# Start-up phase of the hybrid mLSTM/short-conv kernel: gate-row loading, scheduling and buffering of the first v projections, and the lifetime of the start weight pool

A Trainium2 kernel in Tile, reviewed for correctness before it was run.

## The reference

~~~python
import jax, jax.numpy as jnp
from jax import lax
import numpy as np
D_MODEL = 1024
BATCH = 1
SEQ = 2048
DEPTH = 1
D_MIX = 2 * D_MODEL
D_MLSTM = D_MIX // 2
N_MLSTM_HEADS = 4
DV_HEAD = D_MLSTM // N_MLSTM_HEADS
DQK_HEAD = DV_HEAD // 2
D_QK = N_MLSTM_HEADS * DQK_HEAD
D_CONV = D_MIX - D_MLSTM
N_CONV_GROUPS = 16
CONV_WIDTH = 3
CHUNK = 64
EPS = 1e-6
SPLIT_SIZES = (D_QK, D_QK, D_MLSTM, D_MLSTM, D_MLSTM, N_MLSTM_HEADS, N_MLSTM_HEADS,
               D_CONV, D_CONV, D_CONV, D_CONV)
IN_COLS = 2 * D_QK + 3 * D_MLSTM + 2 * N_MLSTM_HEADS + 4 * D_CONV
kernel_name = "hymba_mlstm_shortconv_hybrid"
def _split_points():
    pts = []
    acc = 0
    for s in SPLIT_SIZES[:-1]:
        acc += s
        pts.append(acc)
    return tuple(pts)
def rms_norm(x, g):
    xf = x.astype(jnp.float32)
    y = xf * lax.rsqrt(jnp.mean(xf * xf, axis=-1, keepdims=True) + EPS)
    return (y * g.astype(jnp.float32)).astype(x.dtype)
def group_rms_norm(x, g, n_groups, out_dtype):
    shp = x.shape
    xf = x.astype(jnp.float32).reshape(shp[:-1] + (n_groups, shp[-1] // n_groups))
    xf = xf * lax.rsqrt(jnp.mean(xf * xf, axis=-1, keepdims=True) + EPS)
    return (xf.reshape(shp) * g.astype(jnp.float32)).astype(out_dtype)
def mlstm_chunkwise(q, k, v, log_i, log_f):
    B_, H_, S_, dk = q.shape
    dv = v.shape[-1]
    nc = S_ // CHUNK
    def to_chunks(t):
        t = t.reshape((B_, H_, nc, CHUNK) + t.shape[3:])
        return jnp.moveaxis(t, 2, 0)
    qc = to_chunks(q.astype(jnp.float32))
    kc = to_chunks(k.astype(jnp.float32))
    vc = to_chunks(v.astype(jnp.float32))
    lic = to_chunks(log_i)
    bc = lax.cumsum(to_chunks(log_f), axis=3)
    causal = jnp.tril(jnp.ones((CHUNK, CHUNK), dtype=bool))
    def step(carry, xs):
        C, n, m = carry
        qx, kx, vx, li, b = xs
        D = b[..., :, None] - b[..., None, :] + li[..., None, :]
        D = jnp.where(causal, D, -jnp.inf)
        inter = b + m[..., None]
        m_comb = jnp.maximum(inter, jnp.max(D, axis=-1))
        Dw = jnp.exp(D - m_comb[..., None])
        inter_w = jnp.exp(inter - m_comb)
        s = jnp.einsum('bhtd,bhsd->bhts', qx, kx) * Dw
        num = (jnp.einsum('bhts,bhsv->bhtv', s, vx)
               + inter_w[..., None] * jnp.einsum('bhtd,bhdv->bhtv', qx, C))
        den = jnp.sum(s, axis=-1) + inter_w * jnp.einsum('bhtd,bhd->bht', qx, n)
        h = num / jnp.maximum(jnp.abs(den), jnp.exp(-m_comb))[..., None]
        bL = b[..., -1]
        a = bL[..., None] - b + li
        m_new = jnp.maximum(bL + m, jnp.max(a, axis=-1))
        decay = jnp.exp(bL + m - m_new)
        w = jnp.exp(a - m_new[..., None])
        kw = kx * w[..., None]
        C_new = decay[..., None, None] * C + jnp.einsum('bhsd,bhsv->bhdv', kw, vx)
        n_new = decay[..., None] * n + jnp.sum(kw, axis=2)
        return (C_new, n_new, m_new), h
    init = (jnp.zeros((B_, H_, dk, dv), jnp.float32),
            jnp.zeros((B_, H_, dk), jnp.float32),
            jnp.zeros((B_, H_), jnp.float32))
    _, hs = lax.scan(step, init, (qc, kc, vc, lic, bc))
    return jnp.moveaxis(hs, 0, 2).reshape(B_, H_, S_, dv)
def causal_depthwise_conv(u, w):
    S_ = u.shape[1]
    up = jnp.pad(u, ((0, 0), (CONV_WIDTH - 1, 0), (0, 0)))
    y = w[0] * up[:, 0:S_]
    for j in range(1, CONV_WIDTH):
        y = y + w[j] * up[:, j:j + S_]
    return y
def hybrid_layer(x, g_pre, g_post, w_in, b_i, b_f, g_head, conv_w, g_conv, w_out):
    B_, S_, _ = x.shape
    h = rms_norm(x, g_pre)
    proj = jnp.einsum('bsd,de->bse', h, w_in)
    q, k, v, o, z_m, i_pre, f_pre, u, gate_b, gate_c, z_c = jnp.split(
        proj, _split_points(), axis=-1)
    def heads(t, dh):
        return t.reshape(B_, S_, N_MLSTM_HEADS, dh).transpose(0, 2, 1, 3)
    qh = heads(q, DQK_HEAD) * (DQK_HEAD ** -0.5)
    kh = heads(k, DQK_HEAD)
    vh = heads(v, DV_HEAD)
    log_i = (i_pre.astype(jnp.float32) + b_i.astype(jnp.float32)).transpose(0, 2, 1)
    log_f = jax.nn.log_sigmoid(
        f_pre.astype(jnp.float32) + b_f.astype(jnp.float32)).transpose(0, 2, 1)
    hm = mlstm_chunkwise(qh, kh, vh, log_i, log_f)
    hm = hm.transpose(0, 2, 1, 3).reshape(B_, S_, D_MLSTM)
    hm = group_rms_norm(hm, g_head, N_MLSTM_HEADS, x.dtype)
    y_m = jax.nn.silu(z_m) * jax.nn.sigmoid(o) * hm
    conv = causal_depthwise_conv(gate_c * u, conv_w)
    y_c = jax.nn.silu(z_c) * group_rms_norm(gate_b * conv, g_conv, N_CONV_GROUPS, x.dtype)
    mix = jnp.concatenate([y_m, y_c], axis=-1)
    out = jnp.einsum('bse,ed->bsd', mix, w_out)
    return x + rms_norm(out, g_post)
def setup_inputs(seed: int = 0) -> dict:
    key = jax.random.key(seed)
    ks = jax.random.split(key, 11)
    x = jax.random.normal(ks[0], (BATCH, SEQ, D_MODEL), jnp.float32)
    norm_pre = 1.0 + 0.02 * jax.random.normal(ks[1], (DEPTH, D_MODEL), jnp.float32)
    norm_post = 1.0 + 0.02 * jax.random.normal(ks[2], (DEPTH, D_MODEL), jnp.float32)
    w_in = jax.random.normal(ks[3], (DEPTH, D_MODEL, IN_COLS), jnp.float32) * (D_MODEL ** -0.5)
    b_igate = 0.1 * jax.random.normal(ks[4], (DEPTH, N_MLSTM_HEADS), jnp.float32)
    b_fgate = (jnp.linspace(3.0, 6.0, N_MLSTM_HEADS, dtype=jnp.float32)[None, :]
               + 0.1 * jax.random.normal(ks[5], (DEPTH, N_MLSTM_HEADS), jnp.float32))
    head_norm = 1.0 + 0.02 * jax.random.normal(ks[6], (DEPTH, D_MLSTM), jnp.float32)
    conv_w = jax.random.normal(ks[7], (DEPTH, CONV_WIDTH, D_CONV), jnp.float32) * (CONV_WIDTH ** -0.5)
    conv_norm = 1.0 + 0.02 * jax.random.normal(ks[8], (DEPTH, D_CONV), jnp.float32)
    w_out = jax.random.normal(ks[9], (DEPTH, D_MIX, D_MODEL), jnp.float32) * (D_MIX ** -0.5)
    return {"x": x, "norm_pre": norm_pre, "norm_post": norm_post, "w_in": w_in,
            "b_igate": b_igate, "b_fgate": b_fgate, "head_norm": head_norm,
            "conv_w": conv_w, "conv_norm": conv_norm, "w_out": w_out}
def reference(x, norm_pre, norm_post, w_in, b_igate, b_fgate, head_norm, conv_w, conv_norm, w_out):
    for l in range(DEPTH):
        x = hybrid_layer(x, norm_pre[l], norm_post[l], w_in[l], b_igate[l], b_fgate[l],
                         head_norm[l], conv_w[l], conv_norm[l], w_out[l])
    return x
_drawn_inputs = setup_inputs
def setup_inputs(seed=0):
    import zlib
    import numpy as np
    out = dict(_drawn_inputs(seed))
    spreads = {}
    factors = {'norm_post': 11.309, 'b_igate': 64.0, 'head_norm': 34.611, 'conv_norm': 21.082}
    for name, (base, spread) in spreads.items():
        noise = np.random.default_rng([zlib.crc32(name.encode()), seed]).standard_normal(out[name].shape)
        drawn = base * np.exp(spread * noise) if base else spread * noise
        out[name] = __import__('jax').numpy.asarray(drawn.astype(out[name].dtype))
    for name, factor in factors.items():
        out[name] = (out[name] * factor).astype(out[name].dtype)
    return out
~~~

## The kernel before

This version passed the check below.

Parts that the change does not touch are left out, as marked.

~~~python
from collections import defaultdict
from contextlib import ExitStack
import concourse.bass as bass
import concourse.tile as tile
from concourse import mybir
from concourse.masks import make_identity
from concourse._compat import with_exitstack
F32 = mybir.dt.float32
F32R = mybir.dt.float32r
AF = mybir.ActivationFunctionType
ALU = mybir.AluOpType
PSUM = bass.MemoryType.PSUM
DRAM = bass.MemoryType.DRAM
P = 128
SEQ = 2048
DM = 1024
KT = DM // P
KH = KT // 2
NH = 4
DV = 256
HT = 1024
Q = 512
NC = HT // P
EPS = 1e-6
NEG = -1.0e30
VW = DV + 2
NPAIR = 32
NT = SEQ // P
NOUT = NT // 2
NG = NC // 2
SCALE = float(P) ** -0.5
NPROD = 7
NSTART = 2 * NPROD
PAIRS = (
# ... lines 35 to 63 left out
):
    nc = tc.nc
    ENGINES = (nc.tensor.engine, nc.vector.engine, nc.scalar.engine, nc.gpsimd.engine, nc.sync.engine)
    traced = {}
    def in_order(start=False):
        ins = nc.cur_bb.bb.instructions
        n = traced.pop("n", 0)
        for i in ins[n:]:
# ... lines 72 to 74 left out
            if prev is not None and not start:
                tc.add_manual_dep(
# ... lines 77 to 81 left out
    const = ctx.enter_context(tc.tile_pool(name="const", bufs=1))
    dram = ctx.enter_context(tc.tile_pool(name="dram", bufs=1, space=DRAM))
    def scratch(name, shape):
        return [dram.tile(shape, F32, name=f"{name}{i}") for i in range(2)]
    y_scr = scratch("y_scr", [NC, 2, P, 4, P])
    h_scr = scratch("h_scr", [NH, NC, 2, P, P])
    g_scr = dram.tile([8, P, HT], F32, name="g_scr")
    graw_scr = scratch("graw_scr", [4, NH, HT])
    r_scr = dram.tile([HT], F32, name="r_scr")
# ... lines 91 to 95 left out
    rstd_scr = dram.tile([NC, P], F32, name="rstd_scr")
    hop_scr = dram.tile([NPROD, P, KH, Q], F32, name="hop_scr")
    w_scr = dram.tile([NPAIR, 4, P, Q], F32, name="w_scr")
    o_scr = scratch("o_scr", [8, P, HT])
    wo_scr = [dram.tile([NPROD, P, KH, Q], F32, name=f"wo_scr{i}") for i in range(2)]
    c_scr = dram.tile([NT, P, DM], F32, name="c_scr")
    eps = const.tile([P, 1], F32, name="eps")
    nc.vector.memset(eps, EPS)
    tiny = const.tile([P, 1], F32, name="tiny")
    nc.scalar.activation(tiny, eps, AF.Sqrt)
    ident = const.tile([P, P], F32, name="ident")
    make_identity(nc, ident)
    cmask = const.tile([P, P], F32, name="cmask")
# ... lines 109 to 113 left out
    zero = const.tile([P, P], F32, name="zero")
    nc.vector.memset(zero, 0.0)
    ones = const.tile([P, P], F32, name="ones")
    nc.vector.memset(ones, 1.0)
    mhalf = const.tile([P, 16], F32, name="mhalf")
    nc.vector.memset(mhalf, -0.5)
    gh = const.tile([P, KT], F32, name="gh")
    gc = const.tile([P, KT], F32, name="gc")
    gp = const.tile([P, KT], F32, name="gp")
    cw = const.tile([P, KT, 3], F32, name="cw")
    gb = const.tile([P, 2], F32, name="gb")
    halo = const.tile([P, KT, 2], F32, name="halo")
    nc.vector.memset(halo, 0.0)
    mcar = const.tile([NH, 1], F32, name="mcar")
    nc.vector.memset(mcar, 0.0)
    state = [const.tile([P, VW], F32, name=f"state{h}") for h in range(NH)]
    vH = const.tile([P, 2, VW], F32R, name="vH")
    vL = const.tile([P, 2, VW], F32R, name="vL")
# ... lines 132 to 135 left out
    rs = const.tile([P, NC], F32, name="rs")
    rs0 = const.tile([P, NC], F32, name="rs0")
    GW = 100
    wgt = const.tile([P, KT, GW], F32R, name="wgt")
    nc.vector.tensor_copy(wgt.rearrange("p k f -> p (k f)"), zero[:, 0:1].broadcast_to([P, KT * GW]))
    cpool = ctx.enter_context(tc.tile_pool(name="cpool", bufs=1, side="right"))
    wp = ctx.enter_context(tc.tile_pool(name="wp", bufs=5, side="right"))
    tpool = ctx.enter_context(tc.tile_pool(name="tpool", bufs=10))
    hpool = ctx.enter_context(tc.tile_pool(name="hpool", bufs=1, side="right"))
    sm = ctx.enter_context(tc.tile_pool(name="sm", bufs=2))
    rawp = ctx.enter_context(tc.tile_pool(name="rawp", bufs=9))
    pps = ctx.enter_context(tc.tile_pool(name="pps", bufs=4, space=PSUM))
    ps = ctx.enter_context(tc.tile_pool(name="ps", bufs=1, space=PSUM))
    def t5(name, dtype=F32):
        return tpool.tile([P, Q], dtype, tag="t5", name=name)
    def c4(tag, name, shape=None, dtype=F32):
        return cpool.tile(shape or [P, HT], dtype, tag=tag, name=name, bufs=2 if tag == "cv" else 1)
    def hop_tile(j, part, name, dtype=F32R):
        return hpool.tile([P, KH, Q], dtype, tag=f"h{j}{part}", name=name)
# ... lines 155 to 163 left out
    EVAC, WEIGHT, STORE, OTHER = range(4)
    agenda = defaultdict(list)
    clock = [0]
    seq = [0]
    def on(slot, fn, level=OTHER):
        seq[0] += 1
        agenda[max(slot, clock[0])].append((level, seq[0], fn))
    def later(d, fn, level=OTHER):
        on(clock[0] + d, fn, level)
    def store(dst, src, d=1):
        later(d, lambda: nc.sync.dma_start(dst, src), STORE)
    def run_slot():
        while agenda[clock[0]]:
# ... lines 177 to 184 left out
    TWO = [(0, 2 + c, j) for c, j in (
        (0, 0), (1, 0), (0, 3), (1, 3), (0, 1), (0, 2), (1, 1), (0, 4), (1, 2), (0, 5), (1, 4), (0, 6), (1, 5), (1, 6))]
    wseq = TWO + [(hf, n, j) for hf in range(2) for n in range(NPAIR) if hf or n > 3 for j in range(NPROD)]
    wseq += [(hf, n, j) for hf in (2, 3) for n in range(NOUT) for j in range(NPROD)]
    RAW = (0, None, None, 1, None, 3, None)
    SUM = (None, 2, 1, None, 0, None, 3)
# ... lines 191 to 195 left out
    def load_raw(key, src):
        t = rawp.tile([P, Q], F32, tag="raw", name="wraw")
        nc.sync.dma_start(t if len(src.shape) == 2 else t.rearrange("p (e t) -> p e t", t=P), src)
        wraw[key] = t
    def kept(hf, n):
# ... lines 201 to 203 left out
    def w_load(i):
        hf, n, j = wseq[i]
        if kept(hf, n):
            load_raw((hf, n, j), wt[n, RAW[j]] if SUM[j] is None else w_scr[n, SUM[j]])
            return
        for q in ((0,), (2,), (3,), (1,), (), (), ())[j]:
            load_raw((hf, n, q), wt[n, q] if hf < 2 else y_quarter(hf - 2, 2 * n + q // 2, q % 2))
    def w_sum(i):
        hf, n, j = key = wseq[i]
# ... lines 213 to 215 left out
        A = {q: wraw.get((hf, n, q)) for q in range(4)}
        if RAW[j] is not None:
            wsrc[key] = A[RAW[j]]
            return
        if j == 1:
            t = rawp.tile([P, Q], F32, tag="raw", name="s3")
# ... lines 222 to 226 left out
        elif j == 4:
            t = A[2]
        else:
            t = A[1]
            sub(t, A[1], A[0])
# ... lines 232 to 236 left out
    def w_high(i):
        W = wp.tile([P, 2, KH, P], F32R, tag="w", name="w")
# ... lines 239 to 248 left out
    def mm_prod(bank, W, B, start, stop):
        (wH, wL), (bH, bL) = W, B
        for k in range(KH):
            first = start and k == 0
            kw = {} if start else {"skip_group_check": True}
            nc.tensor.matmul(bank, wH[:, k, :], bH[:, k, :], start=first, stop=False, **kw)
            nc.tensor.matmul(bank, wH[:, k, :], bL[:, k, :], start=False, stop=False, **kw)
            nc.tensor.matmul(bank, wL[:, k, :], bH[:, k, :], start=False, stop=stop and k == KH - 1, **kw)
    S = {}
    def seg(qd):
        return slice(Q * qd, Q * qd + Q)
    def in_sbuf(src, psum):
        if not psum:
            return src
        t = t5("cs")
        nc.scalar.copy(t, src)
        return t
    def turned(t, dst):
        def go():
            tr = t5("tr")
            nc.vector.transpose(tr, t)
            tr3 = tr.rearrange("p (c q) -> p c q", q=32)
# ... lines 271 to 281 left out
    def sigmoid(src):
        dst = t5("sg")
        nc.scalar.activation(dst, src, AF.Sigmoid)
        return dst
    def take_oz(hf, e, ch, qd, src, psum):
        if ch == 0:
            S["so", qd] = sigmoid(src)
        else:
            def go():
                S["z", qd] = (src, sigmoid(src))
            later(1, go)
            if hf == 0:
                later(3, lambda: gate_oz(hf, e, qd))
            else:
                later(1, lambda: readout_load(e, qd))
                later(4, lambda: gate_oz(hf, e, qd))
    def readout_load(e, qd):
        t = S["h", qd] = t5("yh")
        h, dv = divmod(e, 2)
        nc.sync.dma_start(
            t.rearrange("p (c t) -> p c t", t=P),
            h_scr[1][h, 4 * qd : 4 * qd + 4, dv].rearrange("c p t -> p c t"))
# ... lines 304 to 311 left out
    def take_uc(hf, j, ch, qd, src, psum):
# ... lines 313 to 316 left out
        elif qd == 0:
# ... lines 318 to 322 left out
            later(1, go)
        else:
            cu = S["cu"]
            nc.vector.tensor_tensor(cu[:, Q + 2 : HT + 2], src, S.pop(("uc", 1)), ALU.mult)
# ... lines 327 to 335 left out
    def take_bb(hf, g, ch, qd, src, psum):
        cv = S["cv", ch]
        if (ch, qd) == (0, 0):
            S["red"] = sm.tile([P, HT // 32], F32, tag="red", name="red", bufs=1)
# ... lines 340 to 342 left out
        def square():
            sq = t5("sq")
            nc.scalar.activation(sq, cv[:, seg(qd)], AF.Square)
            other = S.pop(("sq", qd), None)
            if other is None:
                S["sq", qd] = sq
            else:
                later(1, lambda: group_stat(g, qd, sq, other))
        if psum:
            mult()
        else:
            later(1, mult)
    def group_stat(g, qd, sq, other):
# ... lines 356 to 365 left out
    def group_norm(g, qd, red):
        bc = t5("bc")
        nc.vector.transpose(bc, red[:, :, None].broadcast_to([P, Q // 32, 32]))
        for ch in range(2):
            cv = S["cv", ch][:, seg(qd)]
            j = 2 * g + ch
            nc.vector.scalar_tensor_tensor(cv, cv, gc[:, j : j + 1], bc, ALU.mult, ALU.mult)
    def take_zz(hf, g, ch, qd, src, psum):
# ... lines 374 to 376 left out
        if psum:
            silu()
        else:
            later(1, silu)
    def gate_zz(hf, g, ch, qd, src, sg):
# ... lines 382 to 388 left out
    TAKE = {"qk": take_qk, "v": take_v, "oz": take_oz, "uc": take_uc, "bb": take_bb, "zz": take_zz}
    def part_store(n, ch, qd, src, psum):
        store(c_scr[2 * n + ch][:, seg(qd)], in_sbuf(src, psum))
    def part_load(n, ch, qd):
        S["pc", ch, qd] = t5("pc")
        nc.sync.dma_start(S["pc", ch, qd], c_scr[2 * n + ch][:, seg(qd)])
    def row_take(n, ch, qd, src, psum):
        t = 2 * n + ch
        end = n == NOUT - 1
        o = S["ot", t, qd] = op.tile([P, Q], F32, tag="ot", name="ot", bufs=4)
        nc.vector.tensor_tensor(o, src, S.pop(("pc", ch, qd)), ALU.add)
        full = ("oss", t) in S
        if not full:
            S["oss", t] = op.tile([P, 2], F32, tag="oss", name="oss", bufs=4)
        ss = S["oss", t][:, qd : qd + 1]
        if full != end:
            S["xr", t] = op.tile([P, DM], F32, tag="xr", name="xr")
            nc.sync.dma_start(S["xr", t], x[t * P : (t + 1) * P, :])
        def square():
            nc.scalar.activation(t5("junk"), o, AF.Square, accum_out=ss)
        def scale():
            nc.vector.tensor_tensor(o, o, S["gpost"][:, seg(qd)], ALU.mult)
# ... lines 411 to 428 left out
    def row_out(t):
        xr, r = S.pop(("xr", t)), S.pop(("oss", t))[:, 0:1]
        for qd in (1, 0):
            o, dst = S.pop(("ot", t, qd)), out[t * P : (t + 1) * P, seg(qd)]
            nc.vector.scalar_tensor_tensor(o, o, r, xr[:, seg(qd)], ALU.mult, ALU.add)
            store(dst, o, 0 if t >= NT - 2 else 1)
    TAKE_OUT = (part_store, row_take)
    def bank_(name):
        return pps.tile([P, Q], F32, tag="pp", name=name)
    def products(hf, n, d_bank):
        bank = {}
        sb = {}
        def take(ch, qd, src, psum=False):
            if hf > 1:
                TAKE_OUT[hf - 2](n, ch, qd, src, psum)
            else:
                kind, i = PAIRS[n]
                TAKE[kind](hf, i, ch, qd, src, psum)
        def evac(j):
# ... lines 448 to 450 left out
            elif j == 1:
                sb["p"] = t5("p")
                nc.scalar.copy(sb["p"], bank["D"])
            elif j == 2:
                sb["u"] = t5("u2")
                nc.scalar.copy(sb["u"], bank["Y"])
            elif j == 3:
                take(0, 0, bank["X"], True)
            elif j == 4:
                c = t5("c22")
                nc.vector.tensor_tensor(c, sb["p"], bank["Y"], ALU.add)
                take(1, 1, c)
            elif j == 5:
                c = t5("c21")
                nc.vector.tensor_tensor(c, sb["u"], bank["D"], ALU.add)
                take(1, 0, c)
            else:
                take(0, 1, bank["Y"], True)
        def step(j):
# ... lines 470 to 479 left out
    def two_pairs():
        steps = {n: products(0, n, lambda name: ps.tile([P, Q], F32, tag="n", name=name, bufs=2)) for n in (2, 3)}
        for _, n, j in TWO:
            steps[n](j)
    def gate_weights():
        raw = S.pop("wg")
        for w in range(2):
            nc.scalar.copy(wgt[:, :, 64 * w : 64 * w + 4], raw[:, :, 4 * w : 4 * w + 4])
            nc.vector.tensor_tensor(
                wgt[:, :, 64 * w + 32 : 64 * w + 36], raw[:, :, 4 * w : 4 * w + 4],
                wgt[:, :, 64 * w : 64 * w + 4].bitcast(F32), ALU.subtract)
    def gate_proj(terms):
        bank = ps.tile([P, Q], F32, tag="n", name="gate", bufs=2)[:GW]
# ... lines 493 to 495 left out
                bank, wgt[:, lo * KH + k, :], B[o][:, k, :], start=i == 0, stop=i == len(todo) - 1)
        return bank
    def gate_take(hf, qd, bank):
        t = t5("graw")[0:GW]
        nc.scalar.copy(t, bank)
        for i in range(4):
            store(graw_scr[hf][i][:, seg(qd)], t[32 * i : 32 * i + NH])
    def plan_gates(hf, s, scaled):
        W32 = HT * NH // P
        wide = lambda a: a.rearrange("h (c q) -> (h c) q", q=W32)
        f, li, e, d, s2, pz = (
            sm.tile([P, W32], F32, tag="g" + n, name="g" + n, bufs=1) for n in ("f", "li", "e", "d", "s2", "p"))
        R = {}
        def load():
            R["raw"] = sm.tile([P, 4, W32], F32, tag="graw", name="graww", bufs=1)
            for i in range(4):
                nc.sync.dma_start(R["raw"][:, i], wide(graw_scr[hf][i]))
            if scaled:
                R["r"] = sm.tile([P, W32], F32, tag="gr", name="gr", bufs=1)
                for h in range(NH):
                    nc.sync.dma_start(R["r"][h * W32 : (h + 1) * W32], r_scr.rearrange("(c q) -> c q", q=W32))
        def combine():
            for w, t in enumerate((li, f)):
                hi, lo = R["raw"][:, 2 * w], R["raw"][:, 2 * w + 1]
                if scaled:
                    nc.vector.tensor_tensor(t, hi, lo, ALU.add)
                    nc.vector.tensor_tensor(t, t, R["r"], ALU.mult)
                    nc.vector.tensor_scalar(t, t, gb[:, w : w + 1], None, ALU.add)
                else:
                    nc.vector.scalar_tensor_tensor(t, hi, gb[:, w : w + 1], lo, ALU.add, ALU.add)
            store(wide(gate_scr[hf][0]), li)
        def decay():
            nc.scalar.activation(e, f, AF.Abs)
            nc.scalar.activation(e, e, AF.Exp, scale=-1.0)
        def log1p_0():
            nc.vector.tensor_scalar(d, e, 2.0, None, ALU.add)
            nc.vector.reciprocal(d, d)
            nc.vector.tensor_tensor(e, e, d, ALU.mult)
            nc.vector.tensor_tensor(s2, e, e, ALU.mult)
            nc.vector.tensor_scalar(pz, s2, 2.0 / 17.0, 2.0 / 15.0, ALU.mult, ALU.add)
        def log1p_1(cs):
            for c in cs:
                nc.vector.tensor_tensor(pz, pz, s2, ALU.mult)
                nc.vector.tensor_scalar(pz, pz, 2.0 / c, None, ALU.add)
        def log1p_2():
            log1p_1((5, 3, 1))
            nc.vector.tensor_tensor(pz, pz, e, ALU.mult)
            nc.vector.scalar_tensor_tensor(f, f, 0.0, pz, ALU.min, ALU.subtract)
            store(wide(gate_scr[hf][1]), f)
        def rows_load():
            for w, key in enumerate(("li", "lf")):
                R[key] = c4("cv", key, [NH, HT])
                nc.sync.dma_start(R[key], gate_scr[hf][w])
        def rows_0():
            R["b"] = c4("rb", "brow", [NH, HT])
# ... lines 551 to 565 left out
        def rows_4():
            b, m, iw = R["b"], R["m"], R["lf"]
            nc.vector.tensor_scalar(iw[:, 0:P], b[:, 0:P], mcar[:, 0:1], None, ALU.add)
            m3 = m.rearrange("p (c t) -> p c t", t=P)
            nc.vector.tensor_tensor(
# ... lines 571 to 577 left out
            iw, m = R["lf"], R["m"]
            nc.scalar.activation(iw, iw, AF.Exp)
            store(row_scr[hf][1], iw)
            nc.scalar.activation(m, m, AF.Exp, scale=-1.0)
        def cols():
            pt = ps.tile([P, 2, NC, NH], F32, tag="g", name="gcol")
            for i, t in enumerate((R["li"], R["m"])):
                for c in range(NC):
                    nc.tensor.transpose(pt[:, i, c, :], t[:, c * P : (c + 1) * P], ident[:NH, :NH])
            R["pt"] = pt
        def cols_take():
            col = sm.tile([P, 2, NC, NH], F32, tag="col", name="col", bufs=2)
            nc.vector.tensor_copy(col, R["pt"])
            S["col", hf] = col
        for d_, fn in (
            (0, load), (3, combine), (4, decay), (5, log1p_0), (6, lambda: log1p_1((13, 11))),
            (7, lambda: log1p_1((9, 7))), (8, log1p_2), (11, rows_load), (14, rows_0), (15, rows_1),
            (16, rows_2), (17, rows_3), (18, rows_4), (19, rows_5), (20, cols), (21, cols_take),
        ):
            on(s + d_, fn)
    def mm3(out_, lhs, rhs, start, stop):
        (aH, aL), (bH, bL) = lhs, rhs
        nc.tensor.matmul(out_, aH, bH, start=start, stop=False)
        nc.tensor.matmul(out_, aH, bL, start=False, stop=False)
        nc.tensor.matmul(out_, aL, bH, start=False, stop=stop)
    def plan_group(hf, h, g, s):
        st = {}
        ts = slice(2 * P * g, 2 * P * g + 2 * P)
        C = state[h]
        def load():
            st["qk"] = ml.tile([P, 2, 2, P], F32, tag="qk", name="qk")
            for i in range(2):
                nc.sync.dma_start(flat(st["qk"][:, i]), qk_scr[i][hf][h][:, ts])
            st["kT"] = ml.tile([P, 2, P], F32, tag="kT", name="kT")
            nc.sync.dma_start(st["kT"], kt_scr[hf][h][ts].rearrange("(c p) d -> p c d", p=P))
            st["v"] = ml.tile([P, 2, DV], F32, tag="v", name="vraw")
            nc.sync.dma_start(st["v"], v_scr[hf][h][ts].rearrange("(c p) d -> p c d", p=P))
            for i, key in enumerate(("R", "iw")):
                st[key] = ml.tile([P, 2, P], F32, tag=key, name=key, bufs=1 + i)
                nc.sync.dma_start(flat(st[key]), row_scr[hf][i, h : h + 1, ts].broadcast_to([P, 2 * P]))
        def weights_0():
            split_h(vH[:, :, :DV], st["v"])
# ... lines 620 to 623 left out
        def weights_1():
            split_l(vH[:, :, :DV], vL[:, :, :DV], st["v"])
            nc.scalar.activation(st["R"], st["R"], AF.Exp)
            st["ss"] = sm.tile([P, 2], F32, tag="hss", name="hss")
        def scores():
            q, k = st["qk"][:, 0], st["qk"][:, 1]
            pt = st["sT"] = ps.tile([P, 2, P], F32, tag="s", name="sT")
            for c in range(2):
# ... lines 632 to 640 left out
        def high(key):
            H = ml.tile([P, 2, P], F32R, tag=key + "H", name=key + "H")
            L = ml.tile([P, 2, P], F32R, tag=key + "L", name=key + "L")
# ... lines 644 to 654 left out
        def state_high():
            cH = ml.tile([P, VW], F32R, tag="cH", name="cH")
            cL = ml.tile([P, VW], F32R, tag="cL", name="cL")
# ... lines 658 to 661 left out
        def chunk(c):
            vc = (vH[:, c, :], vL[:, c, :])
            of = lambda key: tuple(t[:, c, :] for t in st[key])
            pn = st["n", c] = ps.tile([P, VW], F32, tag="n", name="num", bufs=2)
# ... lines 666 to 668 left out
            if not last(c):
                pu = st["u", c] = ps.tile([P, VW], F32, tag="n", name="upd", bufs=2)
# ... lines 671 to 675 left out
        def update(c):
# ... lines 677 to 681 left out
            rd = st["rd", c] = sm.tile([P, 1], F32, tag="rd", name="rd")
            den = st["n", c][:, DV : DV + 1]
            nc.vector.tensor_scalar(rd, den, S["col", hf][:, 1, 2 * g + c, h : h + 1], None, ALU.max)
            nc.vector.scalar_tensor_tensor(rd, den, -1.0, rd, ALU.mult, ALU.max)
            nc.vector.reciprocal(rd, rd)
        def readout(c):
            if not last(c):
                state_high()
            nb = st["num", c] = ml.tile([P, DV], F32, tag="num", name="numsb", bufs=2)
# ... lines 691 to 696 left out
        def out_():
            hT = ml.tile([P, 2, 8, 32], F32, tag="hT", name="hT")
# ... lines 699 to 703 left out
        todo = [
            (-5, load), (-2, weights_0), (-1, weights_1), (0, scores), (1, weigh), (2, lows),
            (3, more_lows), (4, lambda: chunk(0)), (5, lambda: update(0)), (6, lambda: readout(0)),
            (7, state_low), (8, lambda: chunk(1)), (9, lambda: update(1)), (10, lambda: readout(1)),
# ... lines 708 to 715 left out
    def norm_stat(i):
        xn = c4("rb", "xn")
        nc.sync.dma_start(xn, x[HT + i * P : HT + (i + 1) * P, :])
        later(3, lambda: nc.scalar.activation(xn, xn, AF.Square, accum_out=rs[:, i : i + 1]))
    def norm_fin():
        rstd(rs, 1.0 / DM)
        def turn():
            pt = ps.tile([NC, P], F32, tag="g", name="rsT")
            nc.tensor.transpose(pt, rs, ident)
            def go():
                rr = sm.tile([NC, P], F32, tag="rsrow", name="rsrow", bufs=1)
# ... lines 727 to 730 left out
    def norm_bc():
        S["rb"] = c4("rb", "rstdbc")
        nc.sync.dma_start(S["rb"], rstd_scr.rearrange("c t -> (c t)")[None].broadcast_to([P, HT]))
    def hop_load(k):
        S["b", k] = []
        for half in range(2):
            t = c4("cv", "hb")
            nc.sync.dma_start(t, xt[half * KH + k, :, HT:])
            S["b", k].append(t)
    def hop_make(k):
        b1, b2 = S.pop(("b", k))
        B0, B1, B2, B3 = b1[:, seg(0)], b1[:, seg(1)], b2[:, seg(0)], b2[:, seg(1)]
        T = {}
# ... lines 744 to 762 left out
        def fourth():
            T[3], T[4] = t5("hT3"), t5("hT4")
            sub(T[3], B3, B1)
            sub(T[4], B2, T[2])
# ... lines 767 to 770 left out
    STAGE = ("cv", "cv", "cu", "rb")
    def hop_source(pas, j):
        if pas == 1:
            return hop_scr[j]
        half, ch = {0: (0, 0), 3: (1, 0), 6: (1, 1)}.get(j, (None, None))
        if half is None:
            return wo_scr[pas - 2][j]
        r = WOUT0[pas - 2] + half * KH * P
        return wout[r : r + KH * P, seg(ch)].rearrange("(e p) c -> p e c", p=P)
    def hop_fill(pas, m):
        j, half = divmod(m, 2)
        i = m % (4 if pas == 1 else 9)
        ks = slice(2 * half, 2 * half + 2)
        if m == 13 and pas > 1:
            parts = [(slice(k, k + 1), t5("hst")[:, None, :]) for k in (2, 3)]
        elif i < 4:
            parts = [(ks, c4(STAGE[i], "hst", [P, 2, Q]))]
        else:
            parts = [(ks, S["stage"].tile([P, 2, Q], F32, tag=f"st{i}", name="hst"))]
        for ks, t in parts:
            nc.sync.dma_start(t, hop_source(pas, j)[:, ks, :])
        return j, parts
    def hop_high(pas, m):
# ... lines 794 to 798 left out
    def hop_low(pas, m):
        j, parts = S.pop(("fill", pas, m))
        H, L = hops[pas, j]
        for ks, t in parts:
            split_l(H[:, ks], L[:, ks], t)
    def start():
        nc.sync.dma_start(gp, g_pre_t)
        r0 = hop_tile(5, "L", "xs", F32)
        r1 = hop_tile(5, "H", "xs", F32)
        r2 = [c4("cv", "xs", [P, 2, Q]) for _ in range(2)]
        r3 = c4("cu", "xs", [P, 2, Q])
        r3t = [t5("xs") for _ in range(2)]
        rb = c4("rb", "rb0")
        U = {b: (hop_tile(j, "H", f"uH{b}"), hop_tile(j, "L", f"uL{b}"))
             for b, j in ((0, 3), (2, 6), (1, 2), (3, 4))}
        def raw(b, k, n=1):
            if b < 2:
                return (r0, r1)[b][:, k : k + n]
            if b == 2:
                return r2[k // 2][:, k % 2 : k % 2 + n]
            return r3[:, k : k + n] if k < 2 else r3t[k - 2][:, None, :]
        def load(b, k):
            nc.sync.dma_start(raw(b, k)[:, 0], xt[(b // 2) * KH + k, :, seg(b % 2)])
        def col(b, k):
            kk = (b // 2) * KH + k
            return gp[:, kk : kk + 1]
        def u_high(b, k):
            nc.scalar.activation(U[b][0][:, k], raw(b, k)[:, 0], AF.Copy, scale=col(b, k))
        def u_low(b, k):
            H, L = U[b][0][:, k], U[b][1][:, k]
            nc.vector.scalar_tensor_tensor(
                L, raw(b, k)[:, 0], col(b, k), H.bitcast(F32), ALU.mult, ALU.subtract)
        xt_, ssq, dg = {}, {}, {}
        def rows_load(i):
            if i % 2 == 0:
                xt_[i // 2] = hop_tile(i // 4, "HL"[i // 2 % 2], "xrows", F32)
            nc.sync.dma_start(flat(xt_[i // 2])[:, i % 2 * DM : i % 2 * DM + DM], x[i * P : (i + 1) * P, :])
        def squares(i):
            t = flat(xt_[i // 2])[:, i % 2 * DM : i % 2 * DM + DM]
# ... lines 838 to 840 left out
        def diagonal(qd):
            dg[qd] = t5("dg")
            for i in range(4):
                c = 4 * qd + i
                nc.scalar.activation(
                    dg[qd][:, i * P : (i + 1) * P], ident, AF.Copy, scale=rs0[:, c : c + 1])
        def spread(qd):
            ssq[qd] = ps.tile([P, Q], F32, tag="g", name="ssq")
# ... lines 849 to 851 left out
        def norm(b):
            for k in range(KH):
                t = raw(b, k)[:, 0]
                nc.vector.scalar_tensor_tensor(t, t, col(b, k), rb[:, seg(b % 2)], ALU.mult, ALU.mult)
        def parts(*bs):
            return ((0, 2), (2, 1), (3, 1)) if 3 in bs else ((0, 2), (2, 2))
        def diff(o, a, b):
            for k, n in parts(o, a, b):
                sub(raw(o, k, n), raw(a, k, n), raw(b, k, n))
        def fill(j, b, which=slice(None)):
            if (0, j) not in hops:
                hops[0, j] = hop_tile(j, "H", f"hH{j}"), hop_tile(j, "L", f"hL{j}")
            H, L = hops[0, j]
            for k, n in parts(b)[which]:
                split(H[:, k : k + n], L[:, k : k + n], raw(b, k, n))
        A = {}
        def weights(n, q):
            if n == 0 and q < 3:
                W = wp.tile([P, 2, KH, P], F32R, tag="w", name="w")
            else:
                W = startw.tile([P, 2, KH, P], F32R, tag=f"w{n}{q}", name="w")
# ... lines 873 to 876 left out
            first, end = (half, k) == (0, 0), (half, k) == (1, KH - 1)
            nc.tensor.matmul(bank, wH[:, k, :], bH[:, k, :], start=first, stop=False)
            nc.tensor.matmul(bank, wH[:, k, :], bL[:, k, :], start=False, stop=False)
            nc.tensor.matmul(bank, wL[:, k, :], bH[:, k, :], start=False, stop=end)
        def plain(n, ch, qd):
            bank = bank_("u")
            for half in range(2):
                for k in range(KH):
                    plain_k(bank, n, ch, qd, half, k)
            return bank
        def plain_copy(bank):
            t = t5("u")
            nc.scalar.copy(t, bank)
            return t
        def plain_take(n, ch, qd, bank, t=None):
            t = t or t5("u")
            nc.vector.tensor_tensor(t, bank, rb[:, seg(qd)], ALU.mult)
            kind, i = PAIRS[n]
            slot = {("v", 0, 0): 16, ("v", 0, 1): 19, ("v", 1, 0): 21, ("v", 1, 1): 23, ("qk", 1, 1): 15}
            later(slot.get((kind, ch, qd), clock[0]) - clock[0], lambda: TAKE[kind](0, i, ch, qd, t, False))
        load(0, 0)
        load_raw((0, 0, 0), wt[0, 0])
        load(0, 1)
        load_raw((0, 0, 2), wt[0, 2])
        load(0, 2)
        load(0, 3)
        load_raw((0, 0, 1), wt[0, 1])
        load(2, 0)
        load_raw((0, 0, 3), wt[0, 3])
        for k in range(1, KH):
            load(2, k)
        for q in range(4):
            load_raw((0, 1, q), wt[1, q])
        nc.sync.dma_start(gb, gate_bias)
        S["wg"] = sm.tile([P, KT, 8], F32, tag="wgraw", name="wgraw", bufs=1)
        nc.sync.dma_start(S["wg"], wg)
        for i in range(4):
            rows_load(i)
        for b in (1, 3):
            for k in range(KH):
                load(b, k)
        for i in range(4, NC):
            rows_load(i)
        for dst, src in ((gh, g_head), (cw, conv_w), (gc, g_conv)):
            nc.sync.dma_start(dst, src)
        warm = ps.tile([P, 2, P], F32, tag="s", name="warm")
        for _ in range(16):
# ... lines 924 to 941 left out
        run_slot()
        p1 = [plain(1, ch, 0) for ch in range(2)]
        u_high(1, 0)
        u_high(1, 1)
# ... lines 946 to 956 left out
        for ch in range(2):
            plain_take(0, ch, 0, copies[ch], copies[ch])
        for ch in range(2):
            plain_take(1, ch, 0, p1[ch])
        gate_take(0, 0, gate)
        norm(0)
# ... lines 963 to 975 left out
        run_slot()
        nc.sync.dma_start(r_scr.rearrange("(o t) -> o t", o=1), rb[0:1, :])
        p1 = [plain(1, 0, 1)]
        norm(1)
        run_slot()
        norm(3)
        run_slot()
        p1.append(plain(1, 1, 1))
        for ch in range(2):
            plain_take(0, ch, 1, p0[ch])
        run_slot()
        diff(0, 1, 0)
        run_slot()
        gate = gate_proj(((U[1], 0), (U[3], 1)))
        diff(1, 3, 1)
        run_slot()
        plain_take(1, 0, 1, p1[0])
        run_slot()
        plain_take(1, 1, 1, p1[1])
        run_slot()
        on(clock[0], lambda: fill(1, 1))
        on(clock[0], lambda: gate_take(0, 1, gate))
        run_slot()
        on(clock[0], lambda: diff(1, 3, 0))
        run_slot()
        on(NSTART + 2, lambda: diff(2, 2, 1))
        for i, (j, b, at) in enumerate(((2, 1, 0), (4, 0, 3), (5, 2, 5), (6, 3, 7))):
            on(NSTART + at, lambda j=j, b=b: fill(j, b, slice(0, 1)))
            on(NSTART + at + 1, lambda j=j, b=b: fill(j, b, slice(1, None)))
        assert clock[0] == NSTART
    WOUT0 = (HT, 0)
    def wo_make(p, k):
        R = {}
        def load():
            R["a"], R["b"] = c4("cv", "woa"), c4("cv", "wob")
            for half, key in enumerate("ab"):
                r = WOUT0[p] + (half * KH + k) * P
                nc.sync.dma_start(R[key], wout[r : r + P, :])
        def put(j, t):
            store(wo_scr[p][j][:, k, :], t)
# ... lines 1016 to 1023 left out
        def second():
# ... lines 1025 to 1029 left out
            put(5, t[:, 1])
        return (0, load), (4, first), (6, second)
    def o_make(t, half):
        es, ts = slice(4 * half, 4 * half + 4), slice(t * P, (t + 1) * P)
        R = {}
        view = lambda a: a.rearrange("p (e t) -> p e t", t=P)
        def load():
            R["h"], R["g"] = t5("yh"), t5("yg")
            for i in range(2):
                nc.sync.dma_start(
                    view(R["h"])[:, 2 * i : 2 * i + 2, :], h_scr[0][2 * half + i, t].rearrange("e p t -> p e t"))
            nc.sync.dma_start(view(R["g"]), g_scr[es, :, ts].rearrange("e p t -> p e t"))
        def mult():
            nc.vector.tensor_tensor(R["h"], R["h"], R["g"], ALU.mult)
            store(o_scr[0][es, :, ts].rearrange("e p t -> p e t"), view(R["h"]))
        return (0, load), (3, mult)
    U = NPAIR * NPROD
    OZ0 = 24 * NPROD
    in_order(True)
    plan_weights()
    sw = ExitStack()
    startw = sw.enter_context(tc.tile_pool(name="startw", bufs=1))
    start()
    sw.close()
    mlx = ExitStack()
    ml = mlx.enter_context(tc.tile_pool(name="ml", bufs=1, reuse_waits="tile"))
    plan_gates(0, 18, True)
    plan_gates(1, U + 9, False)
    for hf, first in enumerate((47, U + 36)):
        s = first - 10
        for i in range(NH * NG):
            s += 10
            while s % NPROD in (1, 3):
                s += 1
            plan_group(hf, *divmod(i, NG), s)
    for i in range(NC):
        on(60 + 10 * i, lambda i=i: norm_stat(i))
    on(150, norm_fin)
    on(OZ0 + 4, norm_bc)
    for k in range(KH):
        on(OZ0 + 10 + 9 * k, lambda k=k: hop_load(k))
# ... lines 1071 to 1077 left out
    def plan_fill(pas, end):
        for m in range(2 * NPROD):
            s = end - 6 + 11 * m // 14
            n = 4 if pas == 1 else 9
            if m == 13 and pas > 1:
                early = end + 1
            elif m >= n:
                early = end - 6 + 11 * (m - n) // 14 + 2
            elif m < 4:
                early = end - 11 + m // 2
            else:
                early = end - 7 + (m - 4) // 2
            def load(m=m):
                S["fill", pas, m] = hop_fill(pas, m)
            on(early, load)
            on(s, lambda m=m: hop_high(pas, m))
            on(s + 1, lambda m=m: hop_low(pas, m))
    OUT = NOUT * NPROD
    for pas, end in ((1, U), (2, 2 * U), (3, 2 * U + OUT)):
        plan_fill(pas, end)
    two_pairs()
    for n in range(4, NPAIR):
        pair(0, n)
    for n in range(NPAIR):
        if n == NPAIR - 1:
            mlx.close()
            stx = ExitStack()
            S["stage"] = stx.enter_context(tc.tile_pool(name="stage", bufs=1, reuse_waits="tile"))
        pair(1, n)
        if n == 0:
            for qd, terms in enumerate((((0, 0), (3, 1)), ((0, 0), (4, 0), (6, 1)))):
                bank = gate_proj([(hops[1, j], lo) for j, lo in terms])
                later(0, lambda qd=qd, bank=bank: gate_take(1, qd, bank))
    for n in range(NOUT):
        s = 2 * U + OUT + n * NPROD
        for d, ch, qd in ((1, 0, 0), (2, 1, 1), (3, 1, 0), (4, 0, 1)):
            on(s + d, lambda n=n, ch=ch, qd=qd: part_load(n, ch, qd))
# ... lines 1115 to 1117 left out
    for j in range(NPROD):
        if j == 4:
            stx.close()
            op = ctx.enter_context(tc.tile_pool(name="op", bufs=2, reuse_waits="tile"))
            S["gpost"] = op.tile([P, DM], F32, tag="gpost", name="gpost", bufs=1)
            nc.sync.dma_start(S["gpost"], g_post.broadcast_to([P, DM]))
        step(j)
    for n in range(1, NOUT):
# ... lines 1126 to 1128 left out
def kernel(**inputs):
# ... lines 1130 to 1165 left out
    for name, a in host.items():
        a = np.ascontiguousarray(a)
        arrays[f"in_{name}_dram"] = a
        args.append(nc.dram_tensor(f"in_{name}_dram", a.shape, _mybir.dt.from_np(a.dtype), kind="ExternalInput").ap())
    args.append(nc.dram_tensor("out_0_dram", (SEQ, DM), F32, kind="ExternalOutput").ap())
# ... lines 1171 to 1175 left out
~~~

## The change

The change relieves the ten-slot `t5` ring and the sync queue during start-up. The raw gate rows arrive in one strided DMA instead of four, and the `r` rows are loaded one slot later. The first-half v tiles are transposed almost at once. The second-half v tiles wait in a tile named `late`, which takes over the dead start weight slot `w03`. For that, `startw` stays open through `two_pairs()` and `ml` opens afterwards.

~~~diff
--- before.py
+++ after.py
@@ -507,10 +507,10 @@
             sm.tile([P, W32], F32, tag="g" + n, name="g" + n, bufs=1) for n in ("f", "li", "e", "d", "s2", "p"))
         R = {}
         def load():
             R["raw"] = sm.tile([P, 4, W32], F32, tag="graw", name="graww", bufs=1)
-            for i in range(4):
-                nc.sync.dma_start(R["raw"][:, i], wide(graw_scr[hf][i]))
+            nc.sync.dma_start(R["raw"], graw_scr[hf].rearrange("i h (c q) -> (h c) i q", q=W32))
+        def load_r():
             if scaled:
                 R["r"] = sm.tile([P, W32], F32, tag="gr", name="gr", bufs=1)
                 for h in range(NH):
                     nc.sync.dma_start(R["r"][h * W32 : (h + 1) * W32], r_scr.rearrange("(c q) -> c q", q=W32))
@@ -589,9 +589,9 @@
             col = sm.tile([P, 2, NC, NH], F32, tag="col", name="col", bufs=2)
             nc.vector.tensor_copy(col, R["pt"])
             S["col", hf] = col
         for d_, fn in (
-            (0, load), (3, combine), (4, decay), (5, log1p_0), (6, lambda: log1p_1((13, 11))),
+            (0, load), (1, load_r), (3, combine), (4, decay), (5, log1p_0), (6, lambda: log1p_1((13, 11))),
             (7, lambda: log1p_1((9, 7))), (8, log1p_2), (11, rows_load), (14, rows_0), (15, rows_1),
             (16, rows_2), (17, rows_3), (18, rows_4), (19, rows_5), (20, cols), (21, cols_take),
         ):
             on(s + d_, fn)
@@ -888,12 +888,12 @@
             t = t5("u")
             nc.scalar.copy(t, bank)
             return t
         def plain_take(n, ch, qd, bank, t=None):
-            t = t or t5("u")
+            t = t5("u") if t is None else t
             nc.vector.tensor_tensor(t, bank, rb[:, seg(qd)], ALU.mult)
             kind, i = PAIRS[n]
-            slot = {("v", 0, 0): 16, ("v", 0, 1): 19, ("v", 1, 0): 21, ("v", 1, 1): 23, ("qk", 1, 1): 15}
+            slot = {("v", 0, 0): 3, ("v", 1, 0): 3, ("v", 0, 1): 17, ("v", 1, 1): 20, ("qk", 1, 1): 15}
             later(slot.get((kind, ch, qd), clock[0]) - clock[0], lambda: TAKE[kind](0, i, ch, qd, t, False))
         load(0, 0)
         load_raw((0, 0, 0), wt[0, 0])
         load(0, 1)
@@ -988,11 +988,12 @@
         run_slot()
         gate = gate_proj(((U[1], 0), (U[3], 1)))
         diff(1, 3, 1)
         run_slot()
-        plain_take(1, 0, 1, p1[0])
-        run_slot()
-        plain_take(1, 1, 1, p1[1])
+        late = startw.tile([P, 2, Q], F32, tag="w03", name="late")
+        plain_take(1, 0, 1, p1[0], late[:, 0])
+        run_slot()
+        plain_take(1, 1, 1, p1[1], late[:, 1])
         run_slot()
         on(clock[0], lambda: fill(1, 1))
         on(clock[0], lambda: gate_take(0, 1, gate))
         run_slot()
@@ -1049,11 +1050,8 @@
     plan_weights()
     sw = ExitStack()
     startw = sw.enter_context(tc.tile_pool(name="startw", bufs=1))
     start()
-    sw.close()
-    mlx = ExitStack()
-    ml = mlx.enter_context(tc.tile_pool(name="ml", bufs=1, reuse_waits="tile"))
     plan_gates(0, 18, True)
     plan_gates(1, U + 9, False)
     for hf, first in enumerate((47, U + 36)):
         s = first - 10
@@ -1095,8 +1093,11 @@
     OUT = NOUT * NPROD
     for pas, end in ((1, U), (2, 2 * U), (3, 2 * U + OUT)):
         plan_fill(pas, end)
     two_pairs()
+    sw.close()
+    mlx = ExitStack()
+    ml = mlx.enter_context(tc.tile_pool(name="ml", bufs=1, reuse_waits="tile"))
     for n in range(4, NPAIR):
         pair(0, n)
     for n in range(NPAIR):
         if n == NPAIR - 1:
~~~

## The check

The check is the build for the chip, then a run in the instruction-level simulator with its race detector on. The run must end, and the outputs must be finite and agree with the reference within bounds. The ways it can end:

A. it passes
B. a data race: two accesses to the same memory (SBUF, PSUM or DRAM) that nothing orders, a PSUM bank conflict among them
C. a semaphore race: a wait that different increments can meet, or an increment or clear that is not ordered with a wait and can change what the wait sees
D. deadlock or hang: instructions wait on each other for ever, whether the build finds the cycle, the simulator stops, or the run times out
E. NaN or inf turns up in an output or on the way
F. wrong values: finite, but they differ from the reference by more than the check allows
G. a read of memory that was never written or still holds another tile's data, or an access out of bounds
H. the build refuses the kernel: no space, an operand or instruction that the hardware rules do not allow, or a check of the builder such as low-precision accumulation
I. the chip stops the program with an error

## The review, before the run

**Gate load.** `W32 = HT * NH // P` is 32, so `(c q)` splits 1024 into 32 × 32. In `"i h (c q) -> (h c) i q"`, h has stride 1024 = 32 · 32, so h and c merge into 128 rows of stride 32.
- The source is [[32,128],[4096,4],[1,32]] and the target is `[P, 4, W32]`. Shapes agree, the innermost run is contiguous, and row i holds what the old loop put in `R["raw"][:, i]`.
- One read now depends on eight stores (four i, two `qd`) instead of two. `graw_scr` is a tracked DRAM tile, so Tile makes the waits.
- In code order, the last half-0 store is slot 13 (`gate_take` at 12) and the load is 18. For half 1 the stores are at U+8 and the load at U+9.

**`load_r`.** It runs at slot 19 and `combine` at 21. `r_scr` is written at clock 5. With `scaled` false it does nothing, and `combine` then does not read `R["r"]`.

**`late`.** The `w03` weight tile is [P,2,4,128] F32R, 4096 bytes per partition. `late` is [P,2,512] F32, also 4096 bytes.
- Mixed shapes and dtypes under one tag already occur for `cv` and for the `h{j}{part}` tags.
- `startw` has one buffer per tag, so the first write of `late` must wait for the last matmul on `w03`.
- That weight belongs to pair 0, whose `p0` banks are consumed at clock 7. Counting back from `assert clock[0] == NSTART`, `late[:, 0]` is written at clock 10 and `late[:, 1]` at 11. The wait points backwards, so there is no cycle.
- `late` is not a matmul operand, so its F32 dtype raises no rounding issue.
- Each half is written whole before its reader at slot 17 or 20. `late[:, 0]` is [P, Q], as `tensor_tensor` and the transpose need.
- `t5("u") if t is None else t` avoids asking an access pattern for a truth value.

**Pool lifetime.** `two_pairs()` runs 14 steps from clock 14, so `sw.close()` falls at clock 28. The takes at 17 and 20, plus the short delay before their transposes, are traced before that.
- The first `plan_group` has s = 47 and its `load` runs at 42, so the closure name `ml` is bound by then.
- `plan_gates` uses `sm`, `cpool` and `ps`, not `ml`.
- No left-side pool opens between `startw` and `ml`, so stack order holds. `reuse_waits="tile"` orders the first `ml` writes after the readers of `late`.

**`t5` ring, ten slots.** This deserves the least trust, because parts of start-up and `take_v` are not shown.
- The `v` takes with `qd` 0 now run at slot 3. If the clock is already past 3, `max(slot, clock[0])` moves them to the current slot, so none is lost.
- A pessimistic count there is two `r3t`, two `copies`, two v tiles, one `graw`, one transposed k and two transposed v: ten. A v tile is free once transposed, and the `copies` and `graw` stores are traced one slot after their takes.
- A live `dg` would make eleven, but its wait would end with a store or transpose that does not depend on it. A cycle looks unlikely.
- Later pressure falls. The old code held up to four v tiles into slots 16–23; now none sits in the ring, and slots 17–21 need only the transposed tiles.

**PSUM.** In the two changed takes, the `pps` banks are released by the same multiply at the same clock as before. The gate banks are unchanged. No new engine pair meets in a bank.

**DMA ordering.** The skill's DMA page says that only a full completion count shows data landed, and that sharing a queue is not a substitute for waiting on it. Every new DRAM read is of a tile Tile tracks, so it gets such a wait.

**Numerics.** Operands and arithmetic are the same; only time and address change. In the two changed takes, `rb` still multiplies the bank before the bank is released.

Chances: A 83%, B 2%, C 1%, D 6%, E 1%, F 2%, G 2%, H 3%, I 0%.

Forecast: A.

## The result

The version passed the check. It also gave the right result on a Trainium2 chip.

## Which parts matter

Each of these was run through the same check:

- the change without its part at lines 1053 to 1055 (from `sw.close()`) of the kernel before: was refused by the build ("FailWithoutRetryException: tile pool 'ml' is still open when its TileContext ends; release it before the context ends (for a tc.tile(), call free() on the tile) /   line 1175, in kernel: with _tile.TileContext(nc) as tc:")

## Why

The build accepted this version, the simulator run passed, and a Trainium2 chip gave the right result. One partial run is shown. The rest below is read from the code.

**Pool move.** The change moves `sw.close()`, `mlx = ExitStack()` and the `ml` pool from directly after `start()` to directly after `two_pairs()`.
- The partial run kept the old three lines and still had the new ones. The build refused it: "tile pool 'ml' is still open when its TileContext ends".
- The code explains this. The second `mlx = ExitStack()` rebinds the name, so the later `mlx.close()` closes only the second pool, and nothing closes the first.
- That run shows that the insertion needs the deletion; the deletion alone is not run. It stopped at this check, so it does not show what closing `startw` early would do to `late`.

**Lifetime of `late`.** Counting `run_slot()` calls back from `assert clock[0] == NSTART`, `late[:, 0]` is written at clock 10 and `late[:, 1]` at clock 11.
- The new table puts the `qd` 1 v takes at slots 17 and 20. Both fall inside `two_pairs()`, whose 14 steps run from clock 14 to 28. So the readers are traced while `startw` is open.
- This takes pair 1 to be the v pair, as the table suggests. The lines that fill `PAIRS` are left out, and so is `take_v`, which may place the transpose a little later.
- With `sw.close()` before `two_pairs()`, those reads would have been traced after their pool was closed. That single slip is not run.

**Slot of `late`.** The tag `w03` is a weight tile of [P, 2, KH, P], 4096 bytes per partition, and `late` is [P, 2, Q] F32, also 4096.
- In code order the holder comes first: the last pair 0 matmuls appear to be those that fill `p0`, which is consumed at clock 7 (the lines that fill `p0` are left out). The waiter, the first write of `late`, comes at clock 10. The wait points backwards, so these two make no cycle.

**Gate load.** With `W32` = 32, h has stride 1024 = 32 · 32, so `"i h (c q) -> (h c) i q"` gives 128 rows of 32, four times over. That is the shape of `R["raw"]`, and row i holds what the old loop put there.
- The last half-0 store is at slot 13 and the load at 18. For half 1 they are at U+8 and U+9. `graw_scr` is a tracked tile, so the read waits for all eight stores.
- A slip in the index order, such as `(c h)`, would not merge into one stride, so the rearrange might be refused; if it were accepted, heads would be mixed with time. That is not run.

**`load_r`.** It runs at slot 19. `combine`, the reader of `R["r"]`, runs at 21, so the key exists when it is read.

**`t5` ring.** The old table kept the four v tiles until slots 16, 21, 19 and 23. Now the `qd` 0 tiles are taken at slot 3, or at the current slot if the clock is already past it, because `on` uses `max(slot, clock[0])`. The `qd` 1 tiles are not in the ring at all. The accepted build shows that the ten slots do not deadlock. The exact peak cannot be counted from the printed lines.

**Not settled.** No run shows whether `t = t or t5("u")` would have failed on the slice `late[:, 0]`, how much slack the ring has, or whether the change saves time.

## On a chip

The race detector was on and the check reported no gate read unordered with its eight stores, but a simulator run does not show real DMA timing; the Trainium skill's "DMA: Bandwidth & Descriptors" says that only the full completion count shows landed data. Here a chip run also gave the right result, and Tile's tracking of `graw_scr` supplies those waits. How often the chip was run is not shown.

## The review in hindsight

The forecast was right. What carried it was the clock count: `late` written at 10 and 11, readers at 17 and 20, `sw.close()` at 28, and the first `ml` load at 42.

Two steps were weaker than they read. "Each half is written whole before its reader at slot 17 or 20" takes pair 1 to be the v pair without saying that the `PAIRS` entries are left out. For the `t5` ring, "A cycle looks unlikely" stayed a judgement on a count that could reach eleven tiles for ten slots. The review marked that place as least trusted, and the accepted build closed it.

The review checked the stack order of the pools, but did not remark that the three moved lines form a unit. The partial run shows that opening `ml` a second time without closing the first is refused. Both `mlx = ExitStack()` lines are visible in the diff.

## What to carry to other kernels

When a pool's opening or closing is moved, check that the old lines are gone as well as the new ones present: a rebound `ExitStack` left its first pool open here, and the build refused the kernel. When a delayed closure reads a tile, count the slot at which it is traced and compare it with the slot at which the tile's pool is closed. When several row loads are merged into one strided DMA, multiply the strides out to confirm that the grouped dimensions really merge.
